# A change to a kernel

A Trainium2 kernel in Tile for eight cores. Each change is traced through the code before it is run; then its result is given, and at the end why.

## The inputs

From the reference program:

~~~python
D_MODEL = 1024
BATCH = 1
SEQ = 512
DEPTH = 1
HEAD_DIM = 64
N_Q_HEADS = 16
N_KV_HEADS = 4
GROUP = N_Q_HEADS // N_KV_HEADS
ATTN_WIDTH = N_Q_HEADS * HEAD_DIM
KV_WIDTH = N_KV_HEADS * HEAD_DIM
WINDOW = 128
BLOCK = 128
CONV_CH = D_MODEL
CONV_WIDTH = 31
D_FF = 4 * D_MODEL
N_BUCKETS = 32
MAX_DISTANCE = 128
EPS = 1e-6
NEG = -1e30
Q_END = ATTN_WIDTH
K_END = Q_END + KV_WIDTH
V_END = K_END + KV_WIDTH
GLU_END = V_END + 2 * CONV_CH
IN_WIDTH = GLU_END + 2 * D_MODEL
kernel_name = "hybrid_swa_sink_conformer_gated_block"
_drawn_inputs = setup_float32
def setup_float32(seed: int = 0) -> dict:
    key = jax.random.key(0)
    ks = jax.random.split(key, 20)
    f32 = jnp.float32
    def nrm(k, shape, scale):
        return jax.random.normal(k, shape, f32) * scale
    L = DEPTH
    return {
        "x": nrm(ks[0], (BATCH, SEQ, D_MODEL), 1.0),
        "norm_mix_g": 1.0 + nrm(ks[1], (L, D_MODEL), 0.02),
        "w_in": nrm(ks[2], (L, D_MODEL, IN_WIDTH), D_MODEL ** -0.5),
        "q_norm_g": 1.0 + nrm(ks[3], (L, HEAD_DIM), 0.02),
        "k_norm_g": 1.0 + nrm(ks[4], (L, HEAD_DIM), 0.02),
        "attn_sinks": nrm(ks[5], (L, N_Q_HEADS), 0.5),
        "rel_bias": nrm(ks[6], (N_BUCKETS, N_Q_HEADS), 0.5),
        "w_attn_o": nrm(ks[7], (L, ATTN_WIDTH, D_MODEL), ATTN_WIDTH ** -0.5),
        "w_dw": nrm(ks[8], (L, CONV_WIDTH, CONV_CH), CONV_WIDTH ** -0.5),
        "b_dw": nrm(ks[9], (L, CONV_CH), 0.02),
        "conv_ln_g": 1.0 + nrm(ks[10], (L, CONV_CH), 0.02),
        "conv_ln_b": nrm(ks[11], (L, CONV_CH), 0.02),
        "w_conv_out": nrm(ks[12], (L, CONV_CH, D_MODEL), CONV_CH ** -0.5),
        "w_out": nrm(ks[13], (L, D_MODEL, D_MODEL), D_MODEL ** -0.5),
        "norm_mlp_g": 1.0 + nrm(ks[14], (L, D_MODEL), 0.02),
        "w_ff1": nrm(ks[15], (L, D_MODEL, D_FF), D_MODEL ** -0.5),
        "w_ff2": nrm(ks[16], (L, D_FF, D_MODEL), D_FF ** -0.5),
    }
def setup_float32(seed=0):
    import zlib
    import numpy as np
    out = dict(_drawn_inputs(seed))
    spreads = {}
    factors = {'norm_mix_g': 6.096,
     'q_norm_g': 8.0,
     'k_norm_g': 8.0,
     'attn_sinks': 41.795,
     'b_dw': 14.329,
     'conv_ln_g': 29.256,
     'conv_ln_b': 28.194,
     'norm_mlp_g': 8.787}
    for name, (base, spread) in spreads.items():
        noise = np.random.default_rng([zlib.crc32(name.encode()), seed]).standard_normal(out[name].shape)
        drawn = base * np.exp(spread * noise) if base else spread * noise
        out[name] = __import__('jax').numpy.asarray(drawn.astype(out[name].dtype))
    for name, factor in factors.items():
        out[name] = (out[name] * factor).astype(out[name].dtype)
    return out
def setup_inputs():
    return {k: jnp.asarray(v).astype(jnp.bfloat16) for k, v in setup_float32(0).items()}
~~~

## The kernel

This version passes the check below. Lines that stand in the diff are not repeated here, as marked.

~~~python
import numpy as np
import ml_dtypes
import concourse.bass as bass
from concourse import mybir
from concourse.libnrt import (
    TRN2_NUM_CORES_PER_NODE,
    PhysicalAddress,
    get_dma_mask_from_physical,
    logical_to_physical_core_id,
)
BF = mybir.dt.bfloat16
F32 = mybir.dt.float32
ALU = mybir.AluOpType
ACTF = mybir.ActivationFunctionType
AX = mybir.AxisListType
NEG = -1e30
EPS = 1e-6
def input_shard_spec():
    ax = ("core_a", "core_b", "hbm")
    return {
        "attn_sinks": (None, ax),
        "rel_bias": (None, ax),
        "w_attn_o": (None, None, "hbm"),
        "w_dw": (None, None, ax),
        "b_dw": (None, ax),
        "conv_ln_g": (None, ax),
        "conv_ln_b": (None, ax),
        "w_conv_out": (None, None, "hbm"),
        "w_out": (None, "hbm", None),
        "w_ff1": (None, None, "hbm"),
        "w_ff2": (None, None, "hbm"),
    }
def _bucket(n):
    if n < 16:
        return n
    v = 16 + int(np.float32(np.log(np.float32(n) / np.float32(16))) / np.float32(np.log(8.0)) * np.float32(16))
    return min(v, 31)
def _constants():
    c = np.zeros((32, 272), np.float32)
    for i in range(128):
        c[_bucket(127 - i), i] = 1.0
    for q in range(4):
        for e in range(36):
            if 0 <= 30 - e + q <= 30:
                c[30 - e + q, 128 + 36 * q + e] = 1.0
    return c.astype(ml_dtypes.bfloat16)
def kernel(tc, ins, outs):
    nc = tc.nc
    out = outs[0]
    GROUPS = [list(range(8))]
    PE, V, S, G, SY = nc.tensor, nc.vector, nc.scalar, nc.gpsimd, nc.sync
    cst_d = nc.inline_tensor(_constants(), name="cst_tab")
    scr = nc.dram_tensor("bias_scr", [2, 384], BF)
    pid = nc.partition_id()
    tv = G.snap(G.partition_id() // 2)
    fg = G.snap(G.partition_id() % 2 * 4)
    SW = tc.sbuf_pool(name="sbuf", bufs=1)
    PS = tc.psum_pool(name="psum", bufs=1)
    with SW as P, PS as Q, tc.manual_schedule():
        def sb(name, shape, dt=BF, tag=None):
            return P.tile(shape, dt, name=name, tag=tag or name)
# ... lines 62 to 90 stand in the diff
            return a.rearrange("(k p) n -> p k n", p=128)
        wao = sb("wao", [128, 8, 512])
        wco = sb("wco", [128, 8, 512])
        wou = sb("wou", [128, 4, 1024])
        w1 = sb("w1", [128, 8, 2048])
        w2 = [sb(f"w2{j}", [128, 16, 512]) for j in range(2)]
        w2v = rows(ins["w_ff2"][0])
        fh = pid % 2
        queue = []
# ... lines 100 to 108 stand in the diff
        for c0, c1 in ((0, 768), (768, 1536), (1536, 2048)):
            for k in range(8):
                later((c1 - c0) / 1280, w1[:, k, c0:c1], rows(ins["w_ff1"][0])[:, k, c0:c1])
        for j in range(2):
            i = 0
            for n in [1, 2] * 5 + [1]:
                later(0.4 * n, w2[j][:, i:i + n, :], lambda j=j, i=i, n=n: w2v[:, bass.ds((fh if j == 0 else (1 - fh)) * 16 + i, n), :])
                i += n
        budget = [-0.5]
        flow = [True]
# ... lines 119 to 125 stand in the diff
                d = SY.dma_start(out=o, in_=i() if callable(i) else i)
                tc.add_manual_dep(d.ins, ins_.ins.name, mybir.DependencyInfo(mybir.DependencyClass.Sync, mybir.DependencyReason.DATA), reason="pace")
        def mm(o, **kw):
            r = PE.matmul(o, **kw)
            n = 1
            for x in o.shape[1:]:
# ... lines 132 to 160 stand in the diff
            V.tensor_reduce(dlt[:], ident[:].rearrange("a (q c) -> a c q", q=4), axis=AX.X, op=ALU.add)
# ... lines 162 to 250 stand in the diff
        rH = sb("rH", [128, 8, 128])
        rG = sb("rG", [128, 4, 256])
        rS = sb("rS", [128, 8, 8], F32)
        rX = sb("rX", [128, 8, 128])
        rM = sb("rM", [128, 16, 128])
        rF = sb("rF", [128, 4, 1024])
        with tc.collective(replica_groups=GROUPS, shared_outs=[rO[:], rH[:], rG[:], rS[:], rX[:], rM[:], rF[:]], sems=10) as cc:
            sG, sS, sH, sO, sX0, sX1, sM0, sM1, sF0, sF1 = cc.sems
            def arms():
                for arm in tc.SwitchCoreId([mybir.EngineType.Pool], n=TRN2_NUM_CORES_PER_NODE):
                    base = arm.logical - arm.logical % 8
                    r = arm.logical % 8
                    phys = lambda q: logical_to_physical_core_id(base + q, arm.node_id_4, trn_type="TRN2")
                    def send(dst_ap, src_ap, sem, q):
                        dst = phys(q)
                        pa = PhysicalAddress.from_phys(dst)
                        cc.remote_dma(dst_ap, src_ap, remote_sem=sem, pid=pa.pnc, routing_id=pa.rid,
                                      dma_engine_mask=get_dma_mask_from_physical(arm.pa.phys, dst))
# ... lines 269 to 335 stand in the diff
            es = sb("es", [128, 8], F32)
# ... lines 337 to 343 stand in the diff
                    qv = qz[:, h, b * 128:(b + 1) * 128]
                    if b == 0:
                        mm(o[:, 0:128], lhsT=ident[:], rhs=negt[:], start=True, stop=True)
                        mm(o[:, 128:256], lhsT=flip[:], rhs=bias[:, h, 128:256], start=True, stop=False)
                        mm(o[:, 128:256], lhsT=qv, rhs=kn[:, 0:128], start=False, stop=True)
                    else:
                        mm(o[:, :], lhsT=flip[:], rhs=bias[:, h, :], start=True, stop=False)
                        mm(o[:, :], lhsT=qv, rhs=kn[:, (b - 1) * 128:(b + 1) * 128], start=False, stop=True)
            def smax(h):
                hb = slice(4 * h, 4 * h + 4)
                for i in range(2):
                    V.tensor_reduce(mx[:, 4 * h + 2 * i:4 * h + 2 * i + 2], sc[h][i][:], axis=AX.X, op=ALU.max)
                V.tensor_scalar(ngm[:, hb], mx[:, hb], snkb[:, h:h + 1], -1.0, op0=ALU.max, op1=ALU.mult)
            def sexp(h):
                hb = slice(4 * h, 4 * h + 4)
                S.activation(es[:, hb], ngm[:, hb], ACTF.Exp, bias=snkb[:, h:h + 1])
                for b in range(4):
                    S.activation(pr[:, h, b, :], sc[h][b // 2][:, b % 2, :], ACTF.Exp, bias=ngm[:, 4 * h + b:4 * h + b + 1], accum_out=ssum[:, 4 * h + b:4 * h + b + 1])
            def snorm(h):
                hb = slice(4 * h, 4 * h + 4)
                V.tensor_tensor(rden[:, hb], ssum[:, hb], es[:, hb], op=ALU.add)
# ... lines 365 to 441 stand in the diff
            for i in range(2):
                qs = slice(2 * i, 2 * i + 2)
                rq_ = slice(2 - 2 * i, 4 - 2 * i)
                V.tensor_scalar(zz[:, qs, :], xnT[i][:], cols[:, 32:33], cols[:, 33:34], op0=ALU.mult, op1=ALU.add)
# ... lines 446 to 465 stand in the diff
                        mm(p[:, c, :], lhsT=w[:, k, c * 128:(c + 1) * 128], rhs=r[:, k, :], start=(k == 0), stop=(k == 7))
            def wo(m, cs, last=False):
                for d in range(8):
                    for c in cs:
                        mm(xp[d // 2][:, d % 2, :], lhsT=wou[:, c, d * 128:(d + 1) * 128], rhs=m[:, c, :], start=False, stop=last and d % 2 == 1 and c == cs[-1])
            m1 = sb("m1", [128, 4, 128])
            m2 = sb("m2", [128, 4, 128])
# ... lines 473 to 485 stand in the diff
            px = sb("px", [128, 8, 128], tag="px")
            for i in range(2):
                S.activation(px[:, 4 * i:4 * i + 2, :], xp[2 * i][:], ACTF.Copy, scale=0.5)
                V.tensor_scalar(px[:, 4 * i + 2:4 * i + 4, :], xp[2 * i + 1][:], 0.5, None, op0=ALU.mult)
            for r, send, incs in arms():
                send(rX[:, 0:4, :], px[:, 0:4, :], sX0, r ^ 1)
                send(rX[:, 4:8, :], px[:, 4:8, :], sX1, r ^ 1)
                cc.wait_inc(sX0, incs(r ^ 1, r), acquire=[rX[:, 0:4, :]])
                cc.wait_inc(sX1, incs(r ^ 1, r), acquire=[rX[:, 4:8, :]])
            warm(4, "b6")
            x2 = sb("x2", [128, 8, 128])
            ug = sb("ug", [128, 8, 128], tag="pT")
            for i in range(2):
                V.tensor_tensor(x2[:, 4 * i:4 * i + 4, :], px[:, 4 * i:4 * i + 4, :], rX[:, 4 * i:4 * i + 4, :], op=ALU.add)
                for d in (0, 1, 3):
                    d += 4 * i
                    V.tensor_scalar(ug[:, d, :], x2[:, d, :], cols[:, 44 + d:45 + d], None, op0=ALU.mult)
                d = 4 * i + 2
                S.activation(ug[:, d, :], x2[:, d, :], ACTF.Copy, scale=cols[:, 44 + d:45 + d])
            xsq = sb("xsq", [128, 8, 128], tag="xsq")
# ... lines 506 to 512 stand in the diff
                        mm(fp[i][:, c, :], lhsT=w1[:, k, (4 * i + c) * 128:(4 * i + c + 1) * 128], rhs=ug[:, k, :],
                                  start=(k == 0 and c == 0), stop=(k == 7 and c == 3))
            rl = [sb(f"rl{i}", [128, 4, 128], F32, tag=f"f{i % 2}") for i in range(4)]
            ff1(0, range(0, 4))
            ff1(1, range(0, 4))
            ff1(0, range(4, 8))
            ff1(1, range(4, 8))
            for i in range(2, 4):
                ff1(i, range(8))
            for i in range(4):
                S.activation(rl[i][:], fp[i][:], ACTF.Relu)
                V.tensor_tensor(hm[:, 4 * i:4 * i + 4, :], rl[i][:], rl[i][:], op=ALU.mult)
            G.tensor_copy(xw[:], x2[:, bass.ds(fg, 4), :])
            for r, send, incs in arms():
                send(rM[:, 0:8, :], hm[:, 0:8, :], sM0, r ^ 1)
# ... lines 528 to 534 stand in the diff
            V.tensor_scalar(r2[:], q_s[:], 1.0 / 1024, EPS, op0=ALU.mult, op1=ALU.add)
            V.reciprocal(r2[:], r2[:])
            xt = ps("xt", [128, 512], BF, tag="b5")
            for d in range(4):
                PE.transpose(xt[:, d * 128:(d + 1) * 128], xw[:, d, :], ident[:])
            xh = sb("xh", [128, 512])
            S.copy(xh[:], xt[:])
            ff = sb("ff", [128, 512])
            y_ps = [ps(f"y_ps{j}", [128, 256], tag=f"b{j}") for j in range(2)]
            for k in range(16):
                for j in range(2):
                    mm(y_ps[j][:], lhsT=hm[:, k, :], rhs=w2[0][:, k, j * 256:(j + 1) * 256], start=(k == 0), stop=False)
            for j in range(2):
                for k in range(16):
                    mm(y_ps[j][:], lhsT=rM[:, k, :], rhs=w2[1][:, k, j * 256:(j + 1) * 256], start=False, stop=(k == 15))
                V.scalar_tensor_tensor(ff[:, j * 256:(j + 1) * 256], y_ps[j][:], r2[:], xh[:, j * 256:(j + 1) * 256], op0=ALU.mult, op1=ALU.add)
            for r, send, incs in arms():
                for j, s in ((0, sF0), (1, sF1)):
                    c0 = (r % 2) * 512 + j * 256
                    send(rF[:, r // 2, c0:c0 + 256], ff[:, j * 256:(j + 1) * 256], s, 0)
                if r == 0:
                    for j, s in ((0, sF0), (1, sF1)):
                        cc.wait_inc(s, sum(incs(q, 0) for q in range(8)), acquire=[rF[:, :, f * 512 + j * 256:f * 512 + j * 256 + 256] for f in range(2)])
            with tc.If(pid == 0):
                ov = out[0].rearrange("(t p) c -> p t c", p=128)
# ... lines 560 to 563 stand in the diff
~~~

## The check

Each version is built for the chip and then run in the instruction-level simulator with its race detector on. The run must end, and the outputs must be finite and agree with the reference within bounds. A version can fail by a data race, a semaphore race, a deadlock, NaN or inf, wrong values, a read of memory that it has not written, or a refusal by the build. The simulator fills memory that was never written with NaN and refuses most reads of bytes that still belong to an earlier tile. Tile gives a tile its slot at its first write; tiles of one tag take their slots in the order in which the code first writes them, while other ready work may be reordered; a deadlock over slots is found when the kernel is built.

## Change 1, to the kernel above

~~~diff
--- before.py
+++ after.py
@@ -62,29 +62,39 @@
         def ps(name, shape, dt=F32, tag=None):
             return Q.tile(shape, dt, name=name, tag=tag or name)
         LNX, XTH = "natural_log_exp_and_others", "exp_and_others"
-        S.preload_act_table_set(LNX)
         xs = sb("xs", [128, 4, 1024])
         st = sb("st", [42, 128])
         st2 = sb("st2", [10, 128])
-        for t in range(4):
-            (SY if t % 2 == 0 else S).dma_start(out=xs[:, t, :], in_=ins["x"][0, t * 128:(t + 1) * 128, :])
         cst = sb("cst", [32, 272])
         relb = sb("relb", [32, 2])
         snk = sb("snk", [1, 2])
         brow = sb("brow", [1, 128])
-        SY.dma_start(out=st[0:31, :], in_=ins["w_dw"][0])
-        SY.dma_start(out=st[34:42, :], in_=ins["norm_mix_g"][0].rearrange("(k p) -> k p", p=128))
+        ones = sb("ones", [128, 128])
+        wz = sb("wz", [128, 512])
+        V.memset(wz[:], 0.0)
+        V.memset(ones[:], 1.0)
+        ident = sb("ident", [128, 128])
+        for t in range(4):
+            (SY if t % 2 == 0 else S).dma_start(out=xs[:, t, :], in_=ins["x"][0, t * 128:(t + 1) * 128, :])
         S.dma_start(out=cst[:], in_=cst_d[:, :])
-        S.dma_start(out=brow[:], in_=ins["b_dw"][:, :])
+        S.preload_act_table_set(LNX)
+        G.dma_start(out=st[34:42, :], in_=ins["norm_mix_g"][0].rearrange("(k p) -> k p", p=128))
+        G.dma_start(out=st[0:31, :], in_=ins["w_dw"][0])
         G.dma_start(out=st[31:32, :], in_=ins["b_dw"][:, :])
         G.dma_start(out=st[32:33, :], in_=ins["conv_ln_g"][:, :])
         G.dma_start(out=st[33:34, :], in_=ins["conv_ln_b"][:, :])
         wi = sb("wi", [128, 8, 768])
         wv = ins["w_in"][0].rearrange("(k p) n -> p k n", p=128)
         kvh = pid // 2
-        for c0, w, off in ((256, 128, pid * 128), (384, 64, kvh * 64 + 1024), (448, 64, kvh * 64 + 1280),
-                           (128, 128, pid * 128 + 2560), (0, 128, pid * 128 + 1536)):
+        for c0, w, off in ((128, 128, pid * 128 + 2560), (0, 128, pid * 128 + 1536),
+                           (256, 128, pid * 128), (384, 64, kvh * 64 + 1024), (448, 64, kvh * 64 + 1280)):
             SY.dma_start(out=wi[:, :, c0:c0 + w], in_=wv[:, :, bass.ds(off, w)])
+        SY.dma_start(out=relb[:], in_=ins["rel_bias"][:, :])
+        SY.dma_start(out=snk[:], in_=ins["attn_sinks"][:, :])
+        SY.dma_start(out=brow[:], in_=ins["b_dw"][:, :])
+        SY.dma_start(out=st2[0:1, :].rearrange("p (h d) -> p h d", h=2), in_=ins["q_norm_g"][:, :].unsqueeze(1).broadcast_to([1, 2, 64]))
+        SY.dma_start(out=st2[1:2, :].rearrange("p (h d) -> p h d", h=2), in_=ins["k_norm_g"][:, :].unsqueeze(1).broadcast_to([1, 2, 64]))
+        SY.dma_start(out=st2[2:10, :], in_=ins["norm_mlp_g"][0].rearrange("(k p) -> k p", p=128))
         for c0, w, off in ((512, 128, pid * 128 + 3584), (640, 128, pid * 128 + 4608)):
             SY.dma_start(out=wi[:, :, c0:c0 + w], in_=wv[:, :, bass.ds(off, w)])
         def rows(a):
@@ -100,9 +110,9 @@
         def later(cost, o, i):
             queue.append((cost, o, i))
         for k in range(8):
+            later(0.4, wco[:, k, :], rows(ins["w_conv_out"][0])[:, k, :])
+        for k in range(8):
             later(0.4, wao[:, k, :], rows(ins["w_attn_o"][0])[:, k, :])
-        for k in range(8):
-            later(0.4, wco[:, k, :], rows(ins["w_conv_out"][0])[:, k, :])
         for k in range(8):
             h = slice(k % 2 * 512, k % 2 * 512 + 512)
             later(0.4, wou[:, k // 2, h], rows(ins["w_out"][0])[:, k // 2, h])
@@ -119,7 +129,7 @@
         def pump(ins_, dt):
             if not flow[0]:
                 return
-            budget[0] += dt * 1.05
+            budget[0] += dt * 1.3
             while queue and budget[0] >= queue[0][0]:
                 c, o, i = queue.pop(0)
                 budget[0] -= c
@@ -132,29 +142,19 @@
                 n *= x
             pump(r, n * 0.26 / 512)
             return r
-        wz = sb("wz", [128, 512])
-        V.memset(wz[:], 0.0)
-        ones = sb("ones", [128, 128])
-        V.memset(ones[:], 1.0)
         epst = sb("epst", [128, 1], F32)
         V.memset(epst[:], EPS)
+        onesf = sb("onesf", [128, 128], F32)
+        V.memset(onesf[:], 1.0)
         negt = sb("negt", [128, 128])
-        V.memset(negt[:], NEG)
         rv = sb("rv", [2, 384])
-        V.memset(rv[:], NEG)
         hp = sb("hp", [128, 4, 128])
-        ident = sb("ident", [128, 128])
         qz = sb("qz", [128, 2, 512])
-        V.memset(qz[64:128, 0, :], 0.0)
-        V.memset(qz[0:64, 1, :], 0.0)
         G.affine_select(out=ident[:], in_=ones[:], pattern=[[-1, 128]], compare_op=ALU.is_equal, fill=0.0, base=0, channel_multiplier=1)
-        G.dma_start(out=relb[:], in_=ins["rel_bias"][:, :])
-        G.dma_start(out=snk[:], in_=ins["attn_sinks"][:, :])
-        G.dma_start(out=st2[0:1, :].rearrange("p (h d) -> p h d", h=2), in_=ins["q_norm_g"][:, :].unsqueeze(1).broadcast_to([1, 2, 64]))
-        G.dma_start(out=st2[1:2, :].rearrange("p (h d) -> p h d", h=2), in_=ins["k_norm_g"][:, :].unsqueeze(1).broadcast_to([1, 2, 64]))
-        G.dma_start(out=st2[2:10, :], in_=ins["norm_mlp_g"][0].rearrange("(k p) -> k p", p=128))
         flip = sb("flip", [128, 128])
         G.affine_select(out=flip[:], in_=ones[:], pattern=[[1, 128]], compare_op=ALU.is_equal, fill=0.0, base=-127, channel_multiplier=1)
+        mhalf = sb("mhalf", [128, 4], F32)
+        G.memset(mhalf[:], -0.5)
         dlt = sb("dlt", [128, 32])
         psel = sb("psel", [128, 4])
         with nc.allow_low_precision("one-hot sums"):
@@ -162,89 +162,73 @@
             V.tensor_reduce(psel[:], ident[:].rearrange("a (q c) -> a q c", q=4), axis=AX.X, op=ALU.add)
         sh = sb("sh", [128, 4, 136])
         V.memset(sh[:, :, 0:8], 0.0)
+        V.memset(negt[:], NEG)
+        V.memset(rv[:], NEG)
+        V.memset(qz[64:128, 0, :], 0.0)
+        V.memset(qz[0:64, 1, :], 0.0)
         wc = [0]
         def warm(n, bank, src=None):
             d = ps(f"wm{bank}{n}", [128, 512], tag=bank)
             for _ in range(n):
                 PE.matmul(d[:], lhsT=wz[:, 0:128] if src is None else src[:, 0:128], rhs=wz[:] if src is None else src, start=True, stop=True)
-        warm(14, "b7")
+        warm(6, "b7")
         def rsqrt(o, i, tmp, **kw):
             S.activation(tmp, i, ACTF.Ln, bias=epst[:], **kw)
             S.activation(o, tmp, ACTF.Exp, scale=-0.5)
-        us = sb("us", [128, 4, 1024], tag="A")
         uT = sb("uT", [128, 8, 512])
         junk = sb("junk", [128, 1024], tag="px")
         junk2 = sb("junk2", [128, 1024], tag="xsq")
         ssq = sb("ssq", [128, 4], F32)
         rst = sb("rst", [128, 4], F32)
+        rst2 = sb("rst2", [128, 4], F32)
         rtm = sb("rtm", [128, 4], F32)
         tpd = [ps(f"tpd{i}", [128, 2, 512], BF, tag=f"b{i}") for i in range(4)]
         def ssqa(t):
             S.activation(junk[:], xs[:, t, :], ACTF.Square, scale=1.0 / 32, accum_out=ssq[:, t:t + 1])
         def ssqv(t):
             V.scalar_tensor_tensor(junk2[:], xs[:, t, :], 1.0 / 1024, xs[:, t, :], op0=ALU.mult, op1=ALU.mult, accum_out=ssq[:, t:t + 1])
-        def rs(t):
-            rsqrt(rst[:, t:t + 1], ssq[:, t:t + 1], rtm[:, t:t + 1])
-        def usc(t):
-            V.tensor_scalar(us[:, t, :], xs[:, t, :], rst[:, t:t + 1], None, op0=ALU.mult)
         def tr(t):
             for d in range(8):
-                PE.transpose(tpd[d // 2][:, d % 2, t * 128:(t + 1) * 128], us[:, t, d * 128:(d + 1) * 128], ident[:])
+                PE.transpose(tpd[d // 2][:, d % 2, t * 128:(t + 1) * 128], xs[:, t, d * 128:(d + 1) * 128], ident[:])
         cols = sb("cols", [128, 64], F32)
-        cps = ps("cps", [128, 64], BF, tag="b4")
+        cps = ps("cps", [128, 42], tag="b4")
         vps = ps("vps", [128, 4, 36], tag="b5")
         vtap = sb("vtap", [128, 4, 36])
         wt = sb("wt", [128, 4, 36, 32])
-        rb_ps = ps("rb_ps", [128, 512], tag="b5")
         snkb = sb("snkb", [128, 2], F32)
         brow4 = sb("brow4", [1, 4, 4, 32])
-        def tstep(t):
-            tr(t)
-            if t == 0:
-                for g in range(4):
-                    for q in range(4):
-                        PE.matmul(vps[32 * q:32 * q + 32, g, :], lhsT=st[0:31, g * 32:g * 32 + 32], rhs=cst[0:31, 128 + 36 * q:164 + 36 * q], start=True, stop=True)
-            if t == 1:
-                PE.matmul(rb_ps[0:2, 0:128], lhsT=relb[:], rhs=cst[:, 0:128], start=True, stop=True)
-                PE.matmul(rb_ps[:, 128:130], lhsT=ones[0:1, :], rhs=snk[:], start=True, stop=True)
-                warm(1, "b7")
-                PE.transpose(cps[:, 0:42], st[:], ident[0:42, 0:42])
-                PE.transpose(cps[:, 42:52], st2[:], ident[0:10, 0:10])
         ssqa(0)
         ssqv(1)
-        rs(0)
-        usc(0)
-        tstep(0)
-        rs(1)
-        usc(1)
-        tstep(1)
         ssqa(2)
         ssqv(3)
-        rs(2)
-        usc(2)
-        tstep(2)
-        rs(3)
-        usc(3)
-        tstep(3)
+        tr(0)
+        tr(1)
+        PE.matmul(cps[:], lhsT=st[:], rhs=ident[0:42, 0:42], start=True, stop=True)
+        for g in range(4):
+            for q in range(4):
+                PE.matmul(vps[32 * q:32 * q + 32, g, :], lhsT=st[0:31, g * 32:g * 32 + 32], rhs=cst[0:31, 128 + 36 * q:164 + 36 * q], start=True, stop=True)
+        tr(2)
+        tr(3)
+        warm(3, "b7")
+        V.tensor_copy(cols[:, 0:42], cps[:])
         V.tensor_scalar(vtap[:], vps[:], 0.5, None, op0=ALU.mult)
         for g in range(4):
             G.tensor_tensor(wt[:, g, :, :], vtap[:, g, :].unsqueeze(2).broadcast_to([128, 36, 32]), dlt[:].unsqueeze(1).broadcast_to([128, 36, 32]), op=ALU.mult)
-        V.tensor_copy(cols[:, 0:52], cps[:, 0:52])
-        for d in (0, 2, 1, 3, 4, 5, 6, 7):
+        KO = (0, 2, 1, 3, 4, 6, 5, 7)
+        for d in KO:
             g1 = cols[:, 34 + d:35 + d]
             if d in (0, 1, 4, 5, 7):
                 V.tensor_scalar(uT[:, d, :], tpd[d // 2][:, d % 2, :], g1, None, op0=ALU.mult)
             else:
                 S.activation(uT[:, d, :], tpd[d // 2][:, d % 2, :], ACTF.Copy, scale=g1)
-        V.tensor_scalar(cols[:, 32:34], cols[:, 32:34], 0.5, None, op0=ALU.mult)
-        V.tensor_scalar(cols[:, 42:43], cols[:, 42:43], 0.125, None, op0=ALU.mult)
-        V.tensor_copy(rv[:, 128:256], rb_ps[0:2, 0:128])
-        V.tensor_copy(snkb[:], rb_ps[:, 128:130])
-        V.tensor_copy(brow4[:], brow[:].rearrange("o (g c) -> o g c", g=4).unsqueeze(2).broadcast_to([1, 4, 4, 32]))
-        G.dma_start(out=scr[:, :], in_=rv[:])
-        bias = sb("bias", [128, 2, 256])
-        for h in range(2):
-            G.dma_start(out=bias[:, h, :], in_=bass.AP(tensor=scr, offset=h * 384, ap=[[1, 128], [1, 256]]))
+        rsqrt(rst[:], ssq[:], rtm[:])
+        S.activation(rst2[:], rtm[:], ACTF.Exp, scale=-1.0)
+        S.preload_act_table_set(XTH)
+        dg = sb("dg", [128, 4, 128], F32, tag="f2")
+        for t in range(4):
+            V.tensor_scalar(dg[:, t, :], ident[:], rst[:, t:t + 1], None, op0=ALU.mult)
+        rB_ps = ps("rB_ps", [128, 4, 128], tag="b3")
+        rB = sb("rB", [128, 512], F32, tag="A")
         xo = sb("xo", [128, 1, 1024])
         G.tensor_copy(xo[:], xs[:, bass.ds(tv, 1), :])
         rO = sb("rO", [128, 8, 128])
@@ -269,67 +253,104 @@
                     def incs(frm, to):
                         return bin(get_dma_mask_from_physical(phys(frm), phys(to))).count("1")
                     yield r, send, incs
-            KO = (0, 2, 1, 3, 4, 5, 6, 7)
-            qkv = [ps(f"qkv{i}", [128, 2, 256], tag=f"b{6 + i}") for i in range(2)]
+            g_ps = ps("g_ps", [128, 512], tag="b6")
+            a_ps = ps("a_ps", [128, 512], tag="b7")
+            for n, k in enumerate(KO):
+                mm(g_ps[:], lhsT=wi[:, k, 128:256], rhs=uT[:, k, :], start=(n == 0), stop=(n == 7))
+            for t in range(4):
+                PE.matmul(rB_ps[:, t, :], lhsT=onesf[:], rhs=dg[:, t, :], start=True, stop=True)
+            V.tensor_copy(rB[:], rB_ps[:].rearrange("p t m -> p (t m)"))
+            for n, k in enumerate(KO):
+                mm(a_ps[:], lhsT=wi[:, k, 0:128], rhs=uT[:, k, :], start=(n == 0), stop=(n == 7))
+            tg = sb("tg", [128, 512], F32, tag="f0")
+            gr = sb("gr", [128, 512], F32, tag="f3")
+            ar = sb("ar", [128, 512], F32, tag="f1")
+            V.tensor_tensor(gr[:], g_ps[:], rB[:], op=ALU.mult)
+            S.activation(tg[:], gr[:], ACTF.Tanh, scale=0.5)
+            S.preload_act_table_set(LNX)
+            V.tensor_tensor(ar[:], a_ps[:], rB[:], op=ALU.mult)
+            V.scalar_tensor_tensor(hp[:], tg[:].rearrange("c (m q) -> c q m", q=4), 1.0, ar[:].rearrange("c (m q) -> c q m", q=4), op0=ALU.add, op1=ALU.mult)
+            qkv = [ps(f"qkv{i}", [128, 2, 256], tag=f"b{4 + i}") for i in range(2)]
             qss = sb("qss", [128, 4, 3], F32)
             rq = sb("rq", [128, 4, 3], F32)
             qkn = sb("qkn", [128, 4, 4, 64])
             vv = sb("vv", [128, 4, 64])
-            for n, k in enumerate(KO):
-                for b in range(4):
-                    mm(qkv[b // 2][:, b % 2, :], lhsT=uT[:, k, b * 128:(b + 1) * 128], rhs=wi[:, k, 256:512], start=(n == 0 and b % 2 == 0), stop=(n == 7 and b % 2 == 1))
-            for i in range(2):
-                bs = slice(2 * i, 2 * i + 2)
-                sq = sb(f"sq{i}", [128, 2, 3, 64], F32, tag=f"f{1 + i}")
-                pv = qkv[i][:, :, 0:192].rearrange("p b (h d) -> p b h d", d=64)
-                S.activation(sq[:], pv, ACTF.Square, scale=0.125)
-                V.tensor_reduce(qss[:, bs, :], sq[:], axis=AX.X, op=ALU.add)
-                rqv = rq[:, bs, :].rearrange("p b h -> p (b h)")
-                rsqrt(rqv, qss[:, bs, :].rearrange("p b h -> p (b h)"), rqv)
-                V.tensor_tensor(qkn[:, bs, 0:2, :], pv[:, :, 0:2, :], rq[:, bs, 0:2].unsqueeze(3).broadcast_to([128, 2, 2, 64]), op=ALU.mult)
-                V.tensor_tensor(qkn[:, bs, 2:4, :], pv[:, :, 2:3, :].broadcast_to([128, 2, 2, 64]), rq[:, bs, 2:3].unsqueeze(3).broadcast_to([128, 2, 2, 64]), op=ALU.mult)
-            S.preload_act_table_set(XTH)
-            g_ps = ps("g_ps", [128, 512], tag="b4")
-            a_ps = ps("a_ps", [128, 512], tag="b5")
-            for k in range(8):
-                mm(g_ps[:], lhsT=wi[:, k, 128:256], rhs=uT[:, k, :], start=(k == 0), stop=(k == 7))
-            qT = ps("qT", [128, 512], BF, tag="b0")
-            kT = ps("kT", [128, 512], BF, tag="b1")
-            kn = sb("kn", [128, 512])
-            def amm(ks):
-                for k in ks:
-                    mm(a_ps[:], lhsT=wi[:, k, 0:128], rhs=uT[:, k, :], start=(k == 0), stop=(k == 7))
-            def tqk(bs):
-                for b in bs:
-                    PE.transpose(qT[:, b * 128:(b + 1) * 128], qkn[:, b, 0:2, :].rearrange("p h d -> p (h d)"), ident[:])
-                    PE.transpose(kT[:, b * 128:(b + 1) * 128], qkn[:, b, 2:4, :].rearrange("p h d -> p (h d)"), ident[:])
-            tqk((0, 1))
-            amm(range(0, 5))
-            tqk((2, 3))
-            amm(range(5, 8))
-            tg = sb("tg", [128, 512], F32, tag="f0")
-            S.activation(qz[0:64, 0, :], qT[0:64, :], ACTF.Copy, scale=cols[0:64, 42:43])
-            S.activation(tg[:], g_ps[:], ACTF.Tanh, scale=0.5)
-            V.tensor_scalar(kn[:], kT[:], cols[:, 43:44], None, op0=ALU.mult)
-            V.tensor_scalar(qz[64:128, 1, :], qT[64:128, :], cols[64:128, 42:43], None, op0=ALU.mult)
-            for i in range(2):
-                S.copy(vv[:, 2 * i:2 * i + 2, :], qkv[i][:, :, 192:256])
-            S.preload_act_table_set(LNX)
-            V.scalar_tensor_tensor(hp[:], tg[:].rearrange("c (m q) -> c q m", q=4), 1.0, a_ps[:].rearrange("c (m q) -> c q m", q=4), op0=ALU.add, op1=ALU.mult)
-            g2 = [ps(f"g2_ps{i}", [128, 512], tag=("b4", "b2")[i]) for i in range(2)]
-            def gate(i, k0, k1):
-                for k in range(k0, k1):
-                    mm(g2[i][:], lhsT=wi[:, k, 512 + 128 * i:640 + 128 * i], rhs=uT[:, k, :], start=(k == 0), stop=(k == 7))
-            c_ps = ps("c_ps", [128, 4, 128], tag="b5")
-            def conv(g):
-                mm(c_ps[:, g, :], lhsT=brow4[:, g, :, :].rearrange("o q c -> o (q c)"), rhs=ones[0:1, :], start=True, stop=False)
-                for z in range(9):
-                    mm(c_ps[:, g, :], lhsT=wt[:, g, 4 * z:4 * z + 4, :].rearrange("a e c -> a (e c)"), rhs=sh[:, g, 8 - z:136 - z], start=False, stop=(z == 8))
+            rb_ps = ps("rb_ps", [128, 512], tag="b2")
+            def small():
+                PE.matmul(rb_ps[0:2, 0:128], lhsT=relb[:], rhs=cst[:, 0:128], start=True, stop=True)
+                PE.matmul(rb_ps[:, 128:130], lhsT=ones[0:1, :], rhs=snk[:], start=True, stop=True)
+                PE.matmul(rb_ps[:, 192:202], lhsT=st2[:], rhs=ident[0:10, 0:10], start=True, stop=True)
             shp = [ps(f"shp{i}", [128, 2, 128], tag=f"b{i}") for i in range(2)]
             def perm():
                 for g in range(4):
                     for q in range(4):
                         mm(shp[g // 2][32 * q:32 * q + 32, g % 2, :], lhsT=ident[:, 32 * g:32 * g + 32], rhs=hp[:, q, :], start=True, stop=True)
+            def qkvmm(ns):
+                for n in ns:
+                    k = KO[n]
+                    for b in range(4):
+                        mm(qkv[b // 2][:, b % 2, :], lhsT=uT[:, k, b * 128:(b + 1) * 128], rhs=wi[:, k, 256:512], start=(n == 0 and b % 2 == 0), stop=(n == 7 and b % 2 == 1))
+            qkvmm(range(0, 3))
+            small()
+            qkvmm(range(3, 5))
+            perm()
+            qkvmm(range(5, 8))
+            V.tensor_copy(rv[:, 128:256], rb_ps[0:2, 0:128])
+            V.tensor_copy(snkb[:], rb_ps[:, 128:130])
+            V.tensor_copy(cols[:, 42:52], rb_ps[:, 192:202])
+            SY.dma_start(out=scr[:, :], in_=rv[:])
+            bias = sb("bias", [128, 2, 256])
+            for h in range(2):
+                SY.dma_start(out=bias[:, h, :], in_=bass.AP(tensor=scr, offset=h * 384, ap=[[1, 128], [1, 256]]))
+            V.tensor_copy(brow4[:], brow[:].rearrange("o (g c) -> o g c", g=4).unsqueeze(2).broadcast_to([1, 4, 4, 32]))
+            V.tensor_copy(sh[:, 0:2, 8:136], shp[0][:])
+            S.copy(sh[:, 2:4, 8:136], shp[1][:])
+            V.tensor_scalar(cols[:, 32:34], cols[:, 32:34], 0.5, None, op0=ALU.mult)
+            V.tensor_scalar(cols[:, 42:43], cols[:, 42:43], 0.125, None, op0=ALU.mult)
+            cp = [ps(f"c_ps{i}", [128, 2, 128], tag=f"b{2 + i}") for i in range(2)]
+            cb = sb("cb", [128, 4, 128])
+            csq = sb("csq", [128, 4, 128], tag="px")
+            def conv(g):
+                o = cp[g // 2][:, g % 2, :]
+                mm(o, lhsT=brow4[:, g, :, :].rearrange("o q c -> o (q c)"), rhs=ones[0:1, :], start=True, stop=False)
+                for z in range(9):
+                    mm(o, lhsT=wt[:, g, 4 * z:4 * z + 4, :].rearrange("a e c -> a (e c)"), rhs=sh[:, g, 8 - z:136 - z], start=False, stop=(z == 8))
+            for g in range(4):
+                conv(g)
+            sq = [sb(f"sq{i}", [128, 2, 3, 64], F32, tag=f"f{2 + i}") for i in range(2)]
+            pv = [qkv[i][:, :, 0:192].rearrange("p b (h d) -> p b h d", d=64) for i in range(2)]
+            for i in range(2):
+                S.activation(sq[i][:], pv[i], ACTF.Square, scale=0.125)
+            for i in range(2):
+                bs = slice(2 * i, 2 * i + 2)
+                V.tensor_reduce(qss[:, bs, :], sq[i][:], axis=AX.X, op=ALU.add)
+                V.tensor_tensor(qss[:, bs, :], qss[:, bs, :], rst2[:, bs].unsqueeze(2).broadcast_to([128, 2, 3]), op=ALU.mult)
+                rqv = rq[:, bs, :].rearrange("p b h -> p (b h)")
+                rsqrt(rqv, qss[:, bs, :].rearrange("p b h -> p (b h)"), rqv)
+            S.preload_act_table_set(XTH)
+            for i in range(2):
+                bs = slice(2 * i, 2 * i + 2)
+                V.tensor_tensor(rq[:, bs, :], rq[:, bs, :], rst[:, bs].unsqueeze(2).broadcast_to([128, 2, 3]), op=ALU.mult)
+                V.tensor_tensor(qkn[:, bs, 0:2, :], pv[i][:, :, 0:2, :], rq[:, bs, 0:2].unsqueeze(3).broadcast_to([128, 2, 2, 64]), op=ALU.mult)
+                V.tensor_tensor(qkn[:, bs, 2:4, :], pv[i][:, :, 2:3, :].broadcast_to([128, 2, 2, 64]), rq[:, bs, 2:3].unsqueeze(3).broadcast_to([128, 2, 2, 64]), op=ALU.mult)
+            for i in range(2):
+                bs = slice(2 * i, 2 * i + 2)
+                V.tensor_tensor(vv[:, bs, :], qkv[i][:, :, 192:256], rst[:, bs].unsqueeze(2).broadcast_to([128, 2, 64]), op=ALU.mult)
+            for i in range(2):
+                S.copy(cb[:, 2 * i:2 * i + 2, :], cp[i][:])
+                S.activation(csq[:, 2 * i:2 * i + 2, :], cp[i][:], ACTF.Square)
+            qT = ps("qT", [128, 512], BF, tag="b6")
+            kT = ps("kT", [128, 512], BF, tag="b7")
+            kn = sb("kn", [128, 512])
+            for b in range(4):
+                PE.transpose(qT[:, b * 128:(b + 1) * 128], qkn[:, b, 0:2, :].rearrange("p h d -> p (h d)"), ident[:])
+                PE.transpose(kT[:, b * 128:(b + 1) * 128], qkn[:, b, 2:4, :].rearrange("p h d -> p (h d)"), ident[:])
+            S.activation(qz[0:64, 0, :], qT[0:64, :], ACTF.Copy, scale=cols[0:64, 42:43])
+            V.tensor_scalar(kn[:], kT[:], cols[:, 43:44], None, op0=ALU.mult)
+            g2 = [ps(f"g2_ps{i}", [128, 512], tag=("b2", "b3")[i]) for i in range(2)]
+            def gate(i, k0, k1):
+                for k in range(k0, k1):
+                    mm(g2[i][:], lhsT=wi[:, k, 512 + 128 * i:640 + 128 * i], rhs=uT[:, k, :], start=(k == 0), stop=(k == 7))
             mx = sb("mx", [128, 8], F32)
             ngm = sb("ngm", [128, 8], F32)
             ssum = sb("ssum", [128, 8], F32)
@@ -337,7 +358,7 @@
             rden = sb("rden", [128, 8], F32)
             pr = sb("pr", [128, 2, 4, 256])
             pT = sb("pT", [128, 2, 8, 128])
-            sc = [[ps(f"sc{h}{i}", [128, 2, 256], tag=f"b{2 + 4 * h + i}") for i in range(2)] for h in range(2)]
+            sc = [[ps(f"sc{h}{i}", [128, 2, 256], tag=f"b{4 + 2 * h + i}") for i in range(2)] for h in range(2)]
             def scores(h):
                 for b in range(4):
                     o = sc[h][b // 2][:, b % 2, :]
@@ -365,77 +386,48 @@
                 V.reciprocal(rden[:, hb], rden[:, hb])
                 for b in range(4):
                     V.tensor_scalar(pr[:, h, b, :], pr[:, h, b, :], rden[:, 4 * h + b:4 * h + b + 1], None, op0=ALU.mult)
-            tq = [ps(f"tq{h}", [128, 8, 128], BF, tag=f"b{h}") for h in range(2)]
+            tq = [ps(f"tq{h}", [128, 8, 128], BF, tag=f"b{4 + 2 * h}") for h in range(2)]
             def ptrans(h):
                 for b in range(4):
                     for i in range(2):
                         if b == 0 and i == 0:
                             continue
                         PE.transpose(tq[h][:, 2 * b + i, :], pr[:, h, b, i * 128:(i + 1) * 128], ident[:])
-            scores(0)
-            perm()
-            V.tensor_copy(sh[:, 0:2, 8:136], shp[0][:])
-            S.copy(sh[:, 2:4, 8:136], shp[1][:])
-            smax(0)
-            sexp(0)
-            scores(1)
-            smax(1)
-            for g in range(4):
-                conv(g)
-            cb = sb("cb", [128, 4, 128])
-            csq = sb("csq", [128, 4, 128], tag="px")
-            S.copy(cb[:], c_ps[:])
-            V.tensor_tensor(csq[:], cb[:], cb[:], op=ALU.mult)
-            sexp(1)
-            gate(0, 0, 1)
-            s_ps = ps("s_ps", [128, 2, 4], tag="b3")
+            s_ps = ps("s_ps", [128, 2, 4], tag="b0")
             for i, t in ((0, cb), (1, csq)):
                 for g in range(4):
                     mm(s_ps[:, i, :], lhsT=t[:, g, :], rhs=psel[:], start=(g == 0), stop=(g == 3))
-            ct = ps("ct", [128, 4, 128], BF, tag="b5")
+            ct = ps("ct", [128, 4, 128], BF, tag="b1")
             for g in range(4):
                 PE.transpose(ct[:, g, :], cb[:, g, :], ident[:])
             sst = sb("sst", [128, 8], F32)
             cts = sb("cts", [128, 4, 128], tag="xsq")
             V.tensor_scalar(sst[:], s_ps[:].rearrange("p s q -> p (s q)"), 1.0 / 1024, None, op0=ALU.mult)
-            snorm(0)
-            V.tensor_copy(cts[:], ct[:])
-            ptrans(0)
-            V.tensor_copy(pT[:, 0, 1:8, :], tq[0][:, 1:8, :])
-            snorm(1)
             nS = cc.remote_dma_broadcast_einops(rS[:], sst[:], remote_sem=sS, repeat="R p f -> S p R f")
             cc.wait_inc(sS, nS, acquire=[rS[:]])
-            gate(0, 1, 6)
-            ptrans(1)
-            S.copy(pT[:, 1, 1:8, :], tq[1][:, 1:8, :])
-            o_ps = [ps(f"o_ps{i}", [128, 2, 128], tag=f"b{6 + i}") for i in range(2)]
-            def pv_mm(h):
-                for b in range(4):
-                    idx = [(2 * b + i, b - 1 + i) for i in range(2) if not (b == 0 and i == 0)]
-                    for n, (sl, kb) in enumerate(idx):
-                        mm(o_ps[b // 2][h * 64:(h + 1) * 64, b % 2, :], lhsT=vv[:, kb, :], rhs=pT[:, h, sl, :], start=(n == 0), stop=(n == len(idx) - 1))
+            scores(0)
+            V.tensor_scalar(qz[64:128, 1, :], qT[64:128, :], cols[64:128, 42:43], None, op0=ALU.mult)
+            gate(0, 0, 3)
+            smax(0)
+            sexp(0)
+            scores(1)
+            V.tensor_copy(cts[:], ct[:])
             tot = sb("tot", [128, 2, 4], F32)
             V.tensor_reduce(tot[:].rearrange("p s q -> p (s q)"), rS[:].rearrange("p r f -> p f r"), axis=AX.X, op=ALU.add)
             va = sb("va", [128, 4], F32)
             V.tensor_tensor(va[:], tot[:, 0, :], tot[:, 0, :], op=ALU.mult)
             V.tensor_tensor(va[:], tot[:, 1, :], va[:], op=ALU.subtract)
-            V.tensor_scalar(va[:], va[:], 0.0, None, op0=ALU.max)
-            rsqrt(va[:], va[:], va[:])
-            S.preload_act_table_set(XTH)
-            pv_mm(0)
-            gate(0, 6, 8)
-            pv_mm(1)
-            oT = sb("oT", [128, 4, 2, 128])
-            gate(1, 0, 4)
+            V.tensor_scalar(va[:], va[:], 0.0, EPS, op0=ALU.max, op1=ALU.add)
+            G.tensor_tensor(va[:], va[:], mhalf[:], op=ALU.pow)
+            smax(1)
+            sexp(1)
+            gate(0, 3, 8)
             xn = sb("xn", [128, 4, 128])
-            xnT = [ps(f"xnT{i}", [128, 2, 128], BF, tag=f"b{(3, 5)[i]}") for i in range(2)]
+            xnT = [ps(f"xnT{i}", [128, 2, 128], BF, tag=f"b{i}") for i in range(2)]
             for q in range(4):
                 V.tensor_scalar(xn[:, q, :].rearrange("m (g c) -> m g c", g=4), cts[:, :, 32 * q:32 * q + 32], tot[:, 0, q:q + 1], va[:, q:q + 1], op0=ALU.subtract, op1=ALU.mult)
                 PE.transpose(xnT[q // 2][:, q % 2, :], xn[:, q, :], ident[:])
-            gate(1, 4, 8)
-            S.copy(oT[:, 0:2, :, :], o_ps[0][:].unsqueeze(2).broadcast_to([128, 2, 2, 128]))
-            V.tensor_copy(oT[:, 2:4, :, :], o_ps[1][:].unsqueeze(2).broadcast_to([128, 2, 2, 128]))
-            nO = cc.remote_dma_broadcast_einops(rO[:], oT[:].rearrange("p t d f -> p (t d) f"), remote_sem=sO, rearrange="R p S f -> S p R f")
+            gate(1, 0, 3)
             zz = sb("zz", [128, 4, 128], F32, tag="f2")
             th = sb("th", [128, 4, 128], F32, tag="f3")
             hT = sb("hT", [128, 4, 2, 128])
@@ -446,20 +438,44 @@
                 S.activation(th[:, rq_, :], xnT[1 - i][:], ACTF.Tanh, scale=cols[:, 32:33], bias=cols[:, 33:34])
             V.scalar_tensor_tensor(hT[:, :, 0, :].rearrange("c t (m q) -> c t m q", q=4), th[:].rearrange("c q (t m) -> c t m q", t=4), 1.0, zz[:].rearrange("c q (t m) -> c t m q", t=4), op0=ALU.add, op1=ALU.mult)
             V.tensor_copy(hT[:, :, 1, :], hT[:, :, 0, :])
+            flow[0] = True
             nH = cc.remote_dma_broadcast_einops(rH[:], hT[:].rearrange("p t d f -> p (t d) f"), remote_sem=sH, rearrange="R p S f -> S p R f")
+            snorm(0)
+            ptrans(0)
+            V.tensor_copy(pT[:, 0, 1:8, :], tq[0][:, 1:8, :])
+            snorm(1)
+            gate(1, 3, 5)
+            ptrans(1)
+            V.tensor_copy(pT[:, 1, 1:4, :], tq[1][:, 1:4, :])
+            S.copy(pT[:, 1, 4:8, :], tq[1][:, 4:8, :])
+            o_ps = [ps(f"o_ps{i}", [128, 2, 128], tag=f"b{i}") for i in range(2)]
+            def pv_mm(h):
+                for b in range(4):
+                    idx = [(2 * b + i, b - 1 + i) for i in range(2) if not (b == 0 and i == 0)]
+                    for n, (sl, kb) in enumerate(idx):
+                        mm(o_ps[b // 2][h * 64:(h + 1) * 64, b % 2, :], lhsT=vv[:, kb, :], rhs=pT[:, h, sl, :], start=(n == 0), stop=(n == len(idx) - 1))
+            pv_mm(0)
+            gate(1, 5, 8)
+            pv_mm(1)
+            oT = sb("oT", [128, 4, 2, 128])
+            S.copy(oT[:, 0:2, :, :], o_ps[0][:].unsqueeze(2).broadcast_to([128, 2, 2, 128]))
+            V.tensor_copy(oT[:, 2:4, :, :], o_ps[1][:].unsqueeze(2).broadcast_to([128, 2, 2, 128]))
+            nO = cc.remote_dma_broadcast_einops(rO[:], oT[:].rearrange("p t d f -> p (t d) f"), remote_sem=sO, rearrange="R p S f -> S p R f")
             sg = sb("sg", [128, 4, 256])
-            for i in range(2):
-                S.activation(sg[:, :, i * 128:(i + 1) * 128], g2[i][:].rearrange("p (t f) -> p t f", t=4), ACTF.Tanh, scale=0.5)
+            gg = [sb(f"gg{i}", [128, 512], F32, tag=f"f{i}") for i in range(2)]
+            for i in range(2):
+                V.tensor_tensor(gg[i][:], g2[i][:], rB[:], op=ALU.mult)
+                S.activation(sg[:, :, i * 128:(i + 1) * 128], gg[i][:].rearrange("p (t f) -> p t f", t=4), ACTF.Tanh, scale=0.5)
             for r, send, incs in arms():
                 for t in range(4):
                     send(rG[:, r % 4, :], sg[:, t, :], sG, 2 * t + r // 4)
+            cc.wait_inc(sH, nH, acquire=[rH[:]])
             cc.wait_inc(sO, nO, acquire=[rO[:]])
-            cc.wait_inc(sH, nH, acquire=[rH[:]])
             for r, send, incs in arms():
                 cc.wait_inc(sG, sum(incs(r % 2 * 4 + q, r) for q in range(4)), acquire=[rG[:]])
             co_ps = ps("co_ps", [128, 4, 128], tag="b7")
             ao_ps = ps("ao_ps", [128, 4, 128], tag="b6")
-            xp = [ps(f"xp{i}", [128, 2, 128], tag=f"b{(0, 1, 5, 3)[i]}") for i in range(4)]
+            xp = [ps(f"xp{i}", [128, 2, 128], tag=f"b{(4, 5, 0, 1)[i]}") for i in range(4)]
             def colproj(w, r, p):
                 for c in range(4):
                     for k in range(8):
@@ -473,13 +489,13 @@
             mg = sb("mg", [128, 4, 128])
             for d in range(8):
                 mm(xp[d // 2][:, d % 2, :], lhsT=xo[:, 0, d * 128:(d + 1) * 128], rhs=ident[:], start=(d % 2 == 0), stop=False)
+            colproj(wco, rH, co_ps)
+            V.scalar_tensor_tensor(m2[:], rG[:, :, 128:256], 1.0, co_ps[:], op0=ALU.add, op1=ALU.mult)
+            warm(3, "b2")
             colproj(wao, rO, ao_ps)
-            warm(3, "b4")
-            colproj(wco, rH, co_ps)
-            V.scalar_tensor_tensor(m1[:], rG[:, :, 0:128], 1.0, ao_ps[:], op0=ALU.add, op1=ALU.mult)
             for c in range(2):
                 cs = slice(2 * c, 2 * c + 2)
-                V.scalar_tensor_tensor(m2[:, cs, :], rG[:, cs, 128:256], 1.0, co_ps[:, cs, :], op0=ALU.add, op1=ALU.mult)
+                V.scalar_tensor_tensor(m1[:, cs, :], rG[:, cs, 0:128], 1.0, ao_ps[:, cs, :], op0=ALU.add, op1=ALU.mult)
                 V.tensor_tensor(mg[:, cs, :], m1[:, cs, :], m2[:, cs, :], op=ALU.add)
             wo(mg, (0, 1))
             wo(mg, (2, 3), True)
@@ -506,7 +522,7 @@
             xw = sb("xw", [128, 4, 128])
             S.activation(xsq[:], x2[:], ACTF.Square)
             hm = sb("hm", [128, 16, 128], tag="pr")
-            fp = [ps(f"f_ps{i}", [128, 4, 128], tag=f"b{(4, 2, 7, 6)[i]}") for i in range(4)]
+            fp = [ps(f"f_ps{i}", [128, 4, 128], tag=f"b{(2, 3, 7, 6)[i]}") for i in range(4)]
             def ff1(i, ks, cs=range(4)):
                 for c in cs:
                     for k in ks:
@@ -528,7 +544,7 @@
                 send(rM[:, 8:16, :], hm[:, 8:16, :], sM1, r ^ 1)
                 cc.wait_inc(sM0, incs(r ^ 1, r), acquire=[rM[:, 0:8, :]])
                 cc.wait_inc(sM1, incs(r ^ 1, r), acquire=[rM[:, 8:16, :]])
-            q_s = ps("q_s", [128, 1], tag="b3")
+            q_s = ps("q_s", [128, 1], tag="b4")
             for d in range(8):
                 mm(q_s[:], lhsT=xsq[:, d, :], rhs=ones[:, 0:1], start=(d == 0), stop=(d == 7))
             r2 = sb("r2", [128, 1], F32)
@@ -560,4 +576,4 @@
                 for j in range(2):
                     for f in range(2):
                         c0 = f * 512 + j * 256
-                        SY.dma_start(out=ov[:, :, c0:c0 + 256], in_=rF[:, :, c0:c0 + 256])
+                        (SY if f == 0 else S).dma_start(out=ov[:, :, c0:c0 + 256], in_=rF[:, :, c0:c0 + 256])
~~~

### Trace

1. Hunks in order.
 - Loads and early memsets move: `relb`, `snk`, `st2` go to `SY`, `st` to `G`. `wi` columns are loaded in another order.
 - `wco` is queued before `wao`, and the pace becomes `dt * 1.3`.
 - `onesf` and `mhalf` are new; memsets move down.
 - `us` goes: `tr` transposes raw `xs`. `rst2`, `dg` (f2), `rB_ps` (b3), `rB` (A) are new. `cps` becomes an F32 matmul in b4.
 - Glu comes first (`g_ps` b6, `a_ps` b7, `gr` f3, `ar` f1), then `qkv` b4/b5, `rb_ps` b2, `shp` b0/b1, `cp` b2/b3, `qT`/`kT` b6/b7, `g2` b2/b3.
 - `sc` takes b4..b7, `tq` b4/b6. `s_ps`, `ct`, `xnT`, `o_ps` use b0/b1. `va` goes through `ALU.pow` on `G`.
 - `gg` (f0/f1) scales the gates. The waits on sH and sO swap. `xp` takes b4, b5, b0, b1; `colproj(wco...)` comes first; `f_ps` takes b2, b3, b7, b6; `q_s` b4. Half the final stores go to `S`.

2. Are moved operands filled before use? `st` rows come from 0:31, 31, 32, 33 and 34:42, so all 42 are written before `cps`. `st2` rows 0, 1 and 2:10 are ten rows, written by three `SY` loads before `small()`. `cols[:, 0:42]` comes from `cps` and `cols[:, 42:52]` from `rb_ps[:, 192:202]`; st2 row 2 lands at column 44, which `cols[:, 44 + d:45 + d]` expects. `rv` is memset and later overwritten in 128:256, in that order on V. `qz` halves are memset before `scores`. All written.

3. Does the missing `us` scaling return everywhere? `uT` is now x times g1, without rst.
 - `dg[:, t, :]` is diag(rst of block t); `onesf` transposed times it puts rst of token t*128+m in every partition, so `rB` is token-indexed like the columns of `g_ps`, `a_ps` and `g2`.
 - `gr`, `ar` and `gg[i]` multiply by it.
 - For q and k, token is the partition and b the block: `qss` times `rst2` (exp(-ln) = rst squared) gives the scaled mean square, then `rq` times `rst` scales the raw `pv`. `vv` is multiplied by `rst[:, bs]`.
 Every consumer of `uT` (a, g, qkv, two gates) is covered. The broadcasts [128,2,1] to [128,2,3] and [128,2,64] fit.

4. Operand legality. `rB_ps` has both operands F32 and 128 x 128 outputs, 4*128*4 = 2048 bytes, one bank. Each V multiplication with PSUM (`gr`, `ar`, `gg`, `qkn`, `vv`) has one PSUM input, within the limit the Trainium skill's PSUM page gives. `G.tensor_tensor(va[:], va[:], mhalf[:], op=ALU.pow)` reads SBUF only, which that page requires of GpSimd; the base is at least EPS after `op0=ALU.max, op1=ALU.add`, so no NaN arises. Whether that engine takes `pow` the Trainium skill does not say; it remains the weak point.

5. Accumulation flags. `qkvmm` at n=0 starts at b=0 and b=2; b=1 and b=3 find clear bits and overwrite. n=4 adds; n=7 ends. `small()` and `perm()` interleave, but write b2 and b0/b1, so they cannot clear b4/b5 bits. In `conv`, g=1 starts in the bank of g=0 only after z=8 of g=0; the start clears bits and not data, as the PSUM page states. The three `small()` matmuls each start and never accumulate.

6. Bank turnover, by tag.
 - b0: tpd0, shp0, s_ps, xnT0, o_ps0, xp2, y_ps0. b1 likewise with ct.
 - b2: tpd2, rb_ps, cp0, g2[0], warm, f_ps0.
 - b3: tpd3, rB_ps, cp1, g2[1], f_ps1.
 - b4: cps, qkv0, sc00, tq0, xp0, q_s. b5: vps, qkv1, sc01, xp1, xt.
 - b6: warm-free start, g_ps, qT, sc10, tq1, ao_ps, warm, f_ps3. b7: warm, a_ps, kT, sc11, co_ps, f_ps2.
 Could one be first written before its predecessor's last reader in code order? `sc10` needs `qT` free: its last reader, `V.tensor_scalar(qz[64:128, 1, :], ...)`, is emitted after `scores(0)` and before `scores(1)`. `xnT[1]` needs `ct` read: `V.tensor_copy(cts[:], ct[:])` precedes it. `warm(3, "b2")` follows the `gg` read of `g2[0]`. `tq[1]` follows `sexp(1)`. Each closes.

7. SBUF tags. f0: tg, gg0, rl0, rl2. f1: ar, gg1, rl1, rl3. f2: dg, sq0, zz. f3: gr, sq1, th. px: junk, csq, px. xsq: junk2, cts, xsq. First writes match code order; `dg` is last read by the `rB_ps` matmuls, before `sq[0]`; `gr` by the tanh before `sq[1]`. `A` now holds 2 KiB instead of 8 KiB, so space shrinks.

8. Are queued weights emitted before their reading matmuls? `flow` starts True and nothing printed clears it, so the added `flow[0] = True` is inert. Columns by `mm` before the first `colproj`: 4096 + 4096 + 8192 + 2048 + 5120 + 32 + 3840 + 8192 + 1792 + 1024 = 38432. Times 0.26/512 times 1.3 is 25.4, less 0.5 is 24.9. Needed: `wco` 3.2, `wao` 6.4, `wou` 9.6, `w1` 22.4. All have been emitted. Before `y_ps` another 28680 columns bring 43.8 against 35.2 for both `w2`. Nothing is read before it is written.

9. Can queues wait on each other? `SY` holds `scr`, waiting on `rv`, hence on V and `small()`; `small()` needs `relb`, `snk`, `st2`, issued earlier on `SY`. The paced loads behind wait on earlier matmuls, and no matmul before `bias` needs them. V blocks at `tot` until `rS` arrives; the senders need `sst`, earlier on V, so all cores send first. `va` on `G` follows the sS wait, needs V's max and feeds `xn`. sH is sent before sO, and both waits come after both sends; order is indifferent. No cycle.

10. Does `scr` keep its write-before-read order on `SY`? The DMA page says that two DMAs on one queue are unordered without a completion wait. Both accesses name the tensor `scr`, the write through `scr[:, :]` and the read through `bass.AP(tensor=scr, ...)`, so a dependency on the DRAM tensor can be derived, on either queue; the wait itself is not printed. Some doubt stays.

11. Activation tables. LNX precedes Square/Ln/Exp; XTH precedes the first Tanh; LNX returns before the q/k `rsqrt`; XTH follows it. The later Ln for `va` is gone, replaced by `pow`. Remaining functions are Exp, Tanh, Copy, Square and Relu, so no set is missing.

12. The final stores split over `SY` and `S` write disjoint columns c0 = 0, 512, 256, 768, each after the acquired `rF`. `S` takes part in the `If` as `SY` does.

13. Weighing: no certain fault remains. The riskiest new access is `rB`, whose bytes come from `V.tensor_copy(rB[:], rB_ps...)` before `gr` reads them; the residual risks are `pow` on GpSimd and the `scr` ordering. The forecast is a pass.

Verdict before the run: it passes the check (chance of passing: 82 in 100).

### Result

The version passed the check.

## Why change 1 passed

A near version deadlocked:

~~~text
concourse.bass_interp.DeadlockException: Deadlock detected!
Tile sc00_523 (needed by I-548, InstMatmult from kernel.py::139) is waiting for a slot of tag 'b4' of pool 'psum' (bufs=1); all of that tag's slots are held by qkv0_341.
If the tiles on a line above must be live at the same time, raise bufs= for their tag or give some of them another tag.
Core 0, ins I-549, InstMatmult from kernel.py::139 deadlocked waiting for instruction I-548, InstMatmult from kernel.py::139 to start in instruction I-549
Core 0, ins I-550, InstMatmult from kernel.py::139 deadlocked waiting for instruction I-549, InstMatmult from kernel.py::139 to start in instruction I-550
[cut]
~~~

From that version to this one:

~~~diff
--- before.py
+++ after.py
@@ -335,4 +335,7 @@
                 V.tensor_tensor(qkn[:, bs, 2:4, :], pv[i][:, :, 2:3, :].broadcast_to([128, 2, 2, 64]), rq[:, bs, 2:3].unsqueeze(3).broadcast_to([128, 2, 2, 64]), op=ALU.mult)
             for i in range(2):
+                bs = slice(2 * i, 2 * i + 2)
+                V.tensor_tensor(vv[:, bs, :], qkv[i][:, :, 192:256], rst[:, bs].unsqueeze(2).broadcast_to([128, 2, 64]), op=ALU.mult)
+            for i in range(2):
                 S.copy(cb[:, 2 * i:2 * i + 2, :], cp[i][:])
                 S.activation(csq[:, 2 * i:2 * i + 2, :], cp[i][:], ACTF.Square)
@@ -409,7 +412,4 @@
             sexp(0)
             scores(1)
-            for i in range(2):
-                bs = slice(2 * i, 2 * i + 2)
-                V.tensor_tensor(vv[:, bs, :], qkv[i][:, :, 192:256], rst[:, bs].unsqueeze(2).broadcast_to([128, 2, 64]), op=ALU.mult)
             V.tensor_copy(cts[:], ct[:])
             tot = sb("tot", [128, 2, 4], F32)
~~~

The place most likely to break is the PSUM slot hand-over on tag b4 (and b5). `sc` is tagged `b{4 + 2 * h + i}`, so `sc00` takes b4 from `qkv0` and `sc01` takes b5 from `qkv1`. With `bufs=1`, the first matmul of `scores(0)` needs every reader of `qkv0` done. The last reader is `V.tensor_tensor(vv[:, bs, :], qkv[i][:, :, 192:256], ...)`; here it stands after the `qkn` products and ahead of `scores(0)`.

In the near version that line stood after `sexp(0)` and `scores(1)`. Then PE waits for `vv` to release `qkv0`. `vv` stands behind `smax(0)` on V, and `smax(0)` reads `sc[0]`, which PE has not written.

The message names the PE half: `sc00_523`, needed by I-548, waits for b4, held by `qkv0_341`. It is cut before any V line, so the V half is likely, read from the order under `tc.manual_schedule()`. The differing lines only move the two `vv` multiplications, which fits.

The rule, one slot per tag passed on only after the old tile's last reader, comes from the message and the code.

On a chip. No chip run of this version is shown, and a pass in the simulator leaves that open.

The trace in hindsight. The forecast was right. Step 6 should have decided it: it asks whether a tile is "first written before its predecessor's last reader in code order" and lists "cps, qkv0, sc00, tq0" for b4, but tests `sc10`, `xnT[1]`, `warm` and `tq[1]`, never `sc00` against the `vv` read. Step 9's "No cycle" is true, but it follows the DMA and collective queues, not PE against V over b4.

Recounted and right: 38432 and 28680 columns, 24.9 and 43.8 budget, 22.4 and 35.2 cost, column 44, 2048 bytes.

The pass settles `pow` on GpSimd and the `scr` order for the checker only. Step 8 is right about `flow`: the listing and the diff together print every line of the kernel, and none clears it. Step 12 rests on a guess about `S` in the `If`.

To carry over. When a change gives a one-slot PSUM tag to a new tile, find the old tile's last reader and check that no instruction ahead of it on its engine needs the new tile.
